# A change to a kernel

A Trainium2 kernel in raw Bass. Each change is traced through the code before it is run; then its result is given, and at the end why.

## The inputs

From the reference program:

~~~python
D_MODEL = 1024
BATCH = 1
SEQ = 256
DEPTH = 2
DEC_BATCH = 8
DEC_SEQ = 8
PAST_LEN = 1024
PAGE_SIZE = 128
D_MIX = D_MODEL
D_A = D_MIX // 2
H_A = 4
DV_A = D_A // H_A
DQK_A = DV_A // 2
D_B = D_MIX - D_A
H_B = 4
DK_B = D_B // H_B
DV_B = D_B // H_B
CONV_W = 4
CHUNK = 64
Q_BLOCK = 128
D_FF = 2816
N_EXPERTS = 8
TOP_K = 2
D_FF_E = 2816
ALPHA = (2 * DEPTH) ** 0.25
BETA_INIT = (8 * DEPTH) ** -0.25
LN_EPS = 1e-5
N_DENSE = (DEPTH + 1) // 2
N_MOE = DEPTH // 2
A_Q = 2 * H_A * DQK_A
A_K = 2 * H_A * DQK_A
A_V = H_A * DV_A
B_QKV = 3 * D_B
B_BETA = H_B
B_DECAY = H_B
B_GATE = D_B
D_IN = A_Q + A_K + A_V + B_QKV + B_BETA + B_DECAY + B_GATE
SPLIT_IDX = (A_Q, A_Q + A_K, A_Q + A_K + A_V, A_Q + A_K + A_V + B_QKV,
             A_Q + A_K + A_V + B_QKV + B_BETA, A_Q + A_K + A_V + B_QKV + B_BETA + B_DECAY)
kernel_name = 'hymba_diffattn_gdn_deepnorm_adaln_step'
~~~

The reference program's inputs, by name, type and shape:

~~~text
x_prompt: float32 [1, 256, 1024]
x_sample: float32 [8, 8, 1024]
cache_k: float32 [2, 80, 128, 4, 128]
cache_v: float32 [2, 80, 128, 4, 128]
state_conv: float32 [2, 8, 3, 1536]
state_delta: float32 [2, 8, 4, 128, 128]
page_table: int32 [8, 8]
c_prompt: float32 [1, 1024]
c_sample: float32 [8, 1024]
w_in: float32 [2, 1024, 3592]
w_out: float32 [2, 1024, 1024]
lam_params: float32 [2, 4, 64]
subln_a: float32 [2, 128]
conv_w: float32 [2, 4, 1536]
a_log: float32 [2, 4]
dt_bias: float32 [2, 4]
norm_b: float32 [2, 128]
ada_w: float32 [2, 1024, 6144]
ada_b: float32 [2, 6144]
ln1_g: float32 [2, 1024]
ln1_b: float32 [2, 1024]
ln2_g: float32 [2, 1024]
ln2_b: float32 [2, 1024]
dense_w_up: float32 [1, 1024, 5632]
dense_w_down: float32 [1, 2816, 1024]
moe_router: float32 [1, 1024, 8]
moe_router_b: float32 [1, 8]
moe_w_up: float32 [1, 8, 1024, 5632]
moe_w_down: float32 [1, 8, 2816, 1024]
~~~

## The kernel

This version passes the check below. Parts that the changes do not touch are left out, as marked.

~~~python
from contextlib import ExitStack
import math
import numpy as np
import concourse.bass as bass
from concourse import mybir
ALU = mybir.AluOpType
ACT = mybir.ActivationFunctionType
AX = mybir.AxisListType
F32 = mybir.dt.float32
I32 = mybir.dt.int32
P = 128
D = 1024
KT = D // P
SEQ = 256
NSEQ = 8
DSEQ = 8
NS = NSEQ * DSEQ
NTOK = SEQ + NS
DEPTH = 2
H = 4
DQK = 64
# ... lines 22 to 30 left out
PB = 3 + SEQ + NSEQ * (3 + DSEQ) + 1
# ... lines 32 to 37 left out
TILES = [(0, 128), (128, 128), (256, 64)]
# ... lines 39 to 55 left out
C_ID, C_TRI, C_TRIS, C_SAME, C_LEV = 0, 128, 256, 320, 384
# ... lines 57 to 61 left out
C_PAIR = C_GRP + 9
C_KQ = C_PAIR + 64
C_QV = C_KQ + 64
NC = C_QV + 8
# ... lines 66 to 73 left out
SMALL = [(32, 4), (64, 2), (128, 1)]
# ... lines 75 to 77 left out
def places(ci, cj):
    M = SMALL[cj][0]
# ... lines 80 to 134 left out
def trunk_kernel(nc, x_p, x_s, cache_k, cache_v, st_conv, st_delta, ptab, c_p, c_s, w_in, w_out, lam_p,
# ... lines 136 to 138 left out
    with ExitStack() as ctx:
# ... lines 140 to 143 left out
        ps = ctx.enter_context(nc.psum_tensor("ps", [P, 8, 512], F32))
        xT = sb("xT", [P, KT, NTOK])
        hT = sb("hT", [P, KT, NTOK])
# ... lines 147 to 149 left out
        pB = big[:, 12 * NTOK:].rearrange("p (f t) -> p f t", t=PB)
# ... lines 151 to 174 left out
        C = sb("C", [P, NC])
        onesm = sb("onesm", [P, P])
        mean1 = sb("mean1", [P, P])
        cols = sb("cols", [P, 4])
# ... lines 179 to 182 left out
        small = sb("small", [P, 128])
# ... lines 184 to 193 left out
        Sp = sb("Sp", [P, H, P])
# ... lines 195 to 210 left out
            return kring[:, n, :] if n < 4 else khome[:, n - 4, :]
        ptr = ptb[:, 0:4, :].rearrange("p a n -> p (a n)").rearrange("p (a n) -> p a n", a=2)
# ... lines 213 to 226 stand in the diff
        off[0] = 0
        hrow = cut(3 * D).rearrange("p (a n) -> p a n", a=3)
# ... lines 229 to 238 left out
        ident = C[:, C_ID:C_ID + P]
        tri = C[:, C_TRI:C_TRI + P]
        def c3(t, a):
            return t.rearrange("p (h t) -> p h t", h=H)[:, :, 0:a]
# ... lines 243 to 250 left out
        s_adE = sem("mod_rows")
# ... lines 252 to 315 left out
        s_S0 = sem("state_loaded")
        s_gG = sem("g_sums")
        s_gGc = sem("g_sums_copied")
        s_gE = sem("g_exp")
        s_gK = sem("g_kk_kq_k")
        s_gkd = sem("g_kdec")
        s_lm = sem("g_level_mask")
        s_g1 = sem("g_level_P")
        s_g1c = sem("g_level_P_copied")
        s_g2 = sem("g_level_Q")
        s_g2c = sem("g_level_updated")
        s_gR = sem("g_kS")
        s_gRc = sem("g_rT")
        s_gRt = sem("g_r_psum")
        s_gr = sem("g_r")
        s_gV = sem("g_vnew_psum")
        s_gv = sem("g_vnew")
        s_gO = sem("g_o_psum")
        s_gS = sem("g_state_psum")
        s_gSc = sem("g_state")
        s_gkm = sem("g_kdec_masked")
        s_kq = sem("g_kq_packed")
        s_kqS = sem("g_kq_states")
        s_kqc = sem("g_kq_states_copied")
        s_goa = sem("g_o_added")
        s_goq = sem("g_o_squared")
        s_gos = sem("g_o_summed")
        s_gor = sem("g_o_rstd")
        s_mB = sem("gdn_mixed")
# ... lines 345 to 388 left out
        def mods(l, half=0, gate=False):
# ... lines 390 to 543 left out
        def _(pool):
# ... lines 545 to 548 left out
            nc.gpsimd.memset(cols[:, 2:3], -0.5 * math.log(P)).then_inc(s_ones, 1)
            nc.gpsimd.memset(cols[:, 3:4], 1.0).then_inc(s_ones, 1)
# ... lines 551 to 557 left out
            for l in range(DEPTH):
                if l > 0:
                    pool.wait_ge(s_mB, 3 * l)
# ... lines 561 to 578 left out
                store(k_p[l, 0].rearrange("(a p) h d -> p a (h d)", p=P), kst[:, 0:2, :])
                store(k_s[l].rearrange("s t h d -> (s t) (h d)"), kst[0:NS, 2, :])
# ... lines 581 to 588 stand in the diff
                pool.wait_ge(s_gSc, 34 * l + 34)
                store(dl_s[l].rearrange("s h k v -> k s h v"), Ss)
# ... lines 591 to 597 left out
        def _(pe):
            mm, tr = nc.tensor.matmul, nc.tensor.transpose
# ... lines 600 to 615 left out
            def fill(n, b):
                for _ in range(n):
                    mm(ps[:, b, 0:P], onesm[:], mean1[:], start=True, stop=True)
# ... lines 619 to 698 left out
            def small_slot(ci, cj, j, i):
                M, G = SMALL[cj]
# ... lines 701 to 726 left out
            def turn_small(cj, c, i):
                M, G = SMALL[cj]
# ... lines 729 to 752 left out
            def down_small(cj, d, i):
                M, G = SMALL[cj]
# ... lines 755 to 831 left out
            def ada_rows(l, q, k, bank):
                pos = ada_pos(l, q, k)
                pe.wait_ge(*full(pos))
                for g in range(4):
                    m = mm(ps[32 * g:32 * g + 32, bank, :], siluC[:, k, :], ring[:, pos % RING, 512 * g:512 * (g + 1)],
                           start=(k == 0), stop=(k == KT - 1))
                m.then_inc(s_chunk, 1)
            def ada_turn(l, q, bank):
                pe.wait_ge(s_adE, 3 * l + q + 1)
                out = ps[:, bank, 0:144].rearrange("p (g t j) -> p g t j", g=4, t=4)
                for t in range(4):
                    m = mm(out[:, :, t, :], mrow[:, t * P:(t + 1) * P],
                           ident.rearrange("p (g j) -> p g j", g=4)[:, :, 0:9], start=True, stop=True)
                m.then_inc(s_adT, 1)
# ... lines 846 to 850 left out
            for l in range(DEPTH):
# ... lines 852 to 1030 left out
                def next_rows(ks):
                    if l == 0:
                        for k in ks:
                            ada_rows(1, 0, k, 6)
                fill(12, 7)
                pe.wait_ge(s_bt, l + 1)
# ... lines 1037 to 1045 stand in the diff
                    mm(ps[0:nt, 0, 4:8], same, gcol, start=True, stop=True)
                    for h in range(H):
                        mm(ps[:, 1, h * P:h * P + nt], gcol[:, h:h + 1].to_broadcast([nt, P]), triT, start=True, stop=True)
                    for h in range(H):
                        m = mm(ps[:, 2, h * P:h * P + nt], bcol[:, h:h + 1].to_broadcast([nt, P]), ident[0:nt, 0:nt],
                               start=True, stop=True)
                    m.then_inc(s_gG, 1)
                    kT = pB[:, 4:8, c0:c0 + nt]
                    qT = pB[:, 0:4, c0:c0 + nt]
                    for h in range(H):
                        mm(ps[0:nt, 3, h * P:h * P + nt], kT[:, h, :], kT[:, h, :], start=True, stop=True)
                    for h in range(H):
                        mm(ps[0:nt, 4, h * P:h * P + nt], kT[:, h, :], qT[:, h, :], start=True, stop=True)
                    for h in range(H):
# ... lines 1060 to 1100 stand in the diff
                            for h in range(H):
# ... lines 1102 to 1182 stand in the diff
                pe.wait_ge(s_gkd, 3 * l + 1)
# ... lines 1184 to 1199 stand in the diff
                for c in range(4):
                    w = take(POS_WO[l] + c)
# ... lines 1202 to 1236 left out
        def _(act):
# ... lines 1238 to 1248 left out
            def ln_mod(n, l, half):
# ... lines 1250 to 1252 left out
                for k in range(KT):
                    act.wait_ge(s_xn, 4 * n + k // 2 + 1)
                    A(hT[:, k, 0:SEQ], xc[:, k, 0:SEQ], ACT.Identity, scale=mod[:, l, 24 * half + 8 + k, 0:1],
                      bias=mod[:, l, 24 * half + k, 0:1]).then_inc(s_h, 1)
            def ln_post(n, l, half):
                ln_stats(n)
                for k in range(KT):
                    act.wait_ge(s_xn, 4 * n + k // 2 + 1)
                    c = 32 * half + 8 * l + k
                    A(xT[:, k, :], xc[:, k, :], ACT.Identity, scale=vecT[:, 2, c:c + 1],
                      bias=vecT[:, 2, c + 16:c + 17]).then_inc(s_lnin, 1)
# ... lines 1264 to 1276 left out
            def mod_rows(l, q, bank):
                act.wait_ge(s_chunk, ada_pos(l, q, KT - 1) + 1)
                if l or q:
                    act.wait_ge(s_adT, 3 * l + q)
                A(mrow, ps[:, bank, :], ACT.Copy).then_inc(s_adE, 1)
            ln_stats(0)
            for l in range(DEPTH):
# ... lines 1284 to 1333 left out
                for u in range(8):
# ... lines 1335 to 1337 left out
                    for m_ in range(2):
                        m = A(scb[:, u % 2, 512 * m_:512 * m_ + nk], scb[:, u % 2, 512 * m_:512 * m_ + nk], ACT.Exp,
                              bias=small[:, 100 + 4 * (u % 2) + m_:101 + 4 * (u % 2) + m_],
# ... lines 1341 to 1380 left out
                def rows_out(i, a):
                    act.wait_ge(s_sV, 2 * (NPAIR * l + i) + a + 1)
                    A(ob[:, a, :], ps[:, 7 - 2 * a, 0:P], ACT.Copy).then_inc(s_ob, 1)
                def turned_out(i):
                    act.wait_ge(s_oT, NPAIR * l + i + 1)
                    A(oA[:, :, bass.ds(SEQ + i * (2 * DSEQ), 2 * DSEQ)].rearrange("p h (a t) -> p h a t", a=2),
                      ps[:, 6, 0:64].rearrange("p (a h t) -> p h a t", a=2, h=H), ACT.Copy).then_inc(s_sO, 1)
# ... lines 1388 to 1412 left out
                def rinv_out(g):
                    act.wait_ge(s_os, H * l + g + 1)
# ... lines 1415 to 1485 stand in the diff
                    for j in range(UP):
                        act.wait_ge(s_chunk, pos + 2 * j + 1 + e * MLP_POS)
# ... lines 1488 to 1490 left out
                def pack(ci, cj, i):
                    N = places(ci, cj)[3]
                    for k in range(KT):
                        act.wait_ge(s_xeT, KT * i + k + 1)
                        A(XE[:, k, 0:N], ps[:, k, 0:N], ACT.Copy).then_inc(s_xe, 1)
# ... lines 1496 to 1506 left out
                def silu_small(cj, c, i):
                    M, G = SMALL[cj]
# ... lines 1509 to 1519 left out
                def turn_small(cj, c, i):
                    M, G = SMALL[cj]
# ... lines 1522 to 1572 left out
        def _(dve):
# ... lines 1574 to 1612 left out
            def mod_add(l, q, bank):
                dve.wait_ge(s_adT, 3 * l + q + 1)
                for h in range(2):
                    f = 16 * q + 8 * h
                    V.scalar_tensor_tensor(out=mod[:, l, f:f + 8, :], in0=ps[:, bank, 72 * h:72 * h + 72].rearrange("p (f j) -> p f j", j=9),
                                           scalar=1.0 if (q, h) in ((0, 1), (2, 0)) else 0.0,
                                           in1=vecT[:, 0, 48 * l + f:48 * l + f + 8].rearrange("p (f o) -> p f o", o=1).to_broadcast([P, 8, 9]),
                                           op0=ALU.add, op1=ALU.add).then_inc(s_modev, 1)
            ln(0)
            for l in range(DEPTH):
# ... lines 1623 to 1725 left out
                def pair(i):
# ... lines 1727 to 1734 left out
                    V.tensor_reduce(small[:, 108:109], scb[:, 0, :], AX.X, ALU.max, negate=True).then_inc(s_sM, 1)
# ... lines 1736 to 1755 left out
                V.memset(Sp[:], 0.0)
                def level_mask(T, v):
                    nt = TILES[T][1]
# ... lines 1759 to 1818 stand in the diff
                        link(V.tensor_tensor(c3(rT, nt), c3(ps[:, 1, :], nt), c3(Gb_, nt), ALU.mult))
                    link(V.tensor_tensor(c3(rT, nt), pB[:, 8:12, c0:c0 + nt], c3(rT, nt), ALU.subtract))
                    V.tensor_tensor(c3(rT, nt), c3(rT, nt), c3(bbs_, nt), ALU.mult).then_inc(s_gRc, 1)
                def prompt_state(T):
                    nt = P
                    dve.wait_ge(s_gS, 6 * l + T + 1)
# ... lines 1825 to 1838 stand in the diff
                    dve.wait_ge(s_gR, 3 * l + 3)
                    dve.wait_ge(s_gkd, 3 * l + 3)
# ... lines 1841 to 1851 stand in the diff
                            masked_keys(h + 2)
                def mix(T):
                    c0, nt = TILES[T]
                    dve.wait_ge(s_gor, 3 * l + T + 1)
                    g3 = sG[:, 0:H * nt].rearrange("p (h t) -> p h t", h=H)
                    link(V.tensor_tensor(c3(oG, nt), c3(oG, nt), g3, ALU.mult))
                    V.scalar_tensor_tensor(out=mixT[:, 4:8, c0:c0 + nt], in0=c3(oG, nt), scalar=vecT[:, 0, 98 + l:99 + l],
                                           in1=pA[:, 8:12, c0:c0 + nt], op0=ALU.mult, op1=ALU.mult).then_inc(s_mB, 1)
                prepare(0)
                prepare(1)
# ... lines 1862 to 1884 stand in the diff
                    dve.wait_ge(s_chunk, POS_WO[l] + c + 1)
# ... lines 1886 to 1924 left out
                def ff_small(cj, c, i):
                    M, G = SMALL[cj]
# ... lines 1927 to 1938 left out
                def rows(ci, cj, i):
                    M, G = SMALL[cj]
# ... lines 1941 to 2074 left out
~~~

## The check

Each version is built for the chip and then run in the instruction-level simulator with its race detector on. The run must end, and the outputs must be finite and agree with the reference within bounds. A version can fail by a data race, a semaphore race, a deadlock, NaN or inf, wrong values, a read of memory that it has not written, or a refusal by the build. The simulator fills memory that was never written with NaN and refuses most reads of bytes that still belong to an earlier tile.

## Change 1, to the kernel above

~~~diff
--- before.py
+++ after.py
@@ -213,14 +213,19 @@
         off[0] = 0
         Ss = cut(NSEQ * H * P).rearrange("p (s h v) -> p s h v", s=NSEQ, h=H)
         g4 = lambda: cut(512)
-        Gb_e, bbs, DT, LT, QK, LM, X, XT, PP, rT, rr, vn, kd, _, oG, sG = [g4() for _ in range(16)]
-        qd = hT[:, :, :].rearrange("p k t -> p (k t)")[:, 0:512]
+        Gb1, bbs1, DT, LT, QK1, X1, PP1, XT1, qd1, rT, rr, vn, kd1, s2, oG, sG = [g4() for _ in range(16)]
+        flat = hT[:, :, :].rearrange("p k t -> p (k t)")
+        qd0 = flat[:, 0:512]
+        Gb2, bbs2, QK2, XT2, qd2 = [flat[:, 512 + 256 * i:768 + 256 * i] for i in range(5)]
+        kd2, X2 = flat[:, 1792:2304], flat[:, 2304:2560]
+        LM2, PP2 = s2[:, 0:256], s2[:, 256:512]
+        LT2 = LT[:, 64:320]
         off[0] = 0
-        Gb_e1, bbs1, QK1, XT1, qd1, kd1, X1, PP1 = [g4() for _ in range(8)]
-        PREP = [(Gb_e, bbs, QK, XT, qd, kd, DT, LT, LM, X, PP), (Gb_e1, bbs1, QK1, XT1, qd1, kd1, rT, rr, vn, X1, PP1),
-                (Gb_e, bbs, QK, XT, qd, kd, DT, LT, LM, X, PP)]
-        LEVEL_BANKS = [(6, 7, 0), (1, 2, 3), (6, 7, 0)]
-        kdm = (DT, LT), (LM, X)
+        Gb0, bbs0, QK0, XT0, kd0, LM0, X0, PP0 = [g4() for _ in range(8)]
+        PREP = [(Gb0, bbs0, QK0, XT0, qd0, kd0, DT, LT, LM0, X0, PP0), (Gb1, bbs1, QK1, XT1, qd1, kd1, rT, rr, vn, X1, PP1),
+                (Gb2, bbs2, QK2, XT2, qd2, kd2, QK2, LT2, LM2, X2, PP2)]
+        LEVEL_BANKS = [(6, 7, 0), (1, 2, 3), (7, 5, 0)]
+        kdm = (DT, LT), (X1, PP1)
         base = NSEQ * H * P + 2 * 512
         kqp = region[:, base:base + H * 144].rearrange("p (h s j) -> p h s j", h=H, s=9)
         Rsb = region[:, base + 3 * 512:base + 5 * 512]
@@ -581,8 +586,7 @@
                 pool.wait_ge(s_tailc, l + 1)
                 store(cv_p[l, 0], rowb[0:3, :])
                 store(cv_s[l].rearrange("s r n -> (s r) n"), rowb[3:27, :])
-                pool.wait_ge(s_gor, 3 * l + 2)
-                pool.wait_ge(s_mB, 3 * l + 2)
+                pool.wait_ge(s_gSc, 34 * l + 1)
                 pool.dma_start(Ss, st_delta[l].rearrange("s h k v -> k s h v")).then_inc(s_S0, 16)
                 pool.wait_ge(s_gSc, 34 * l + 2)
                 store(dl_p[l, 0].rearrange("h k v -> k h v"), Sp[:])
@@ -1037,9 +1041,7 @@
                 pe.wait_ge(s_l2d, 4 * (l + 1))
                 def prepare(T):
                     c0, nt = TILES[T]
-                    smp = T == 2
-                    triT = C[0:nt, C_TRIS:C_TRIS + nt] if smp else tri
-                    same = C[0:nt, C_SAME:C_SAME + nt] if smp else onesm[:]
+                    triT, same = tri, onesm[:]
                     gcol = small[0:nt, 24 + 4 * T:28 + 4 * T]
                     bcol = small[0:nt, 36 + 4 * T:40 + 4 * T]
                     mm(ps[0:nt, 0, 0:4], triT, gcol, start=True, stop=True)
@@ -1060,41 +1062,34 @@
                         m = tr(ps[0:nt, 5, h * P:(h + 1) * P], kT[:, h, :], ident)
                     m.then_inc(s_gK, 1)
                 def levels(tiles):
-                    nt = TILES[tiles[0]][1]
-                    lev = 3 if tiles[0] == 2 else 7
-                    w = len(tiles)
-                    for v in range(lev):
+                    nt, w = P, len(tiles)
+                    for v in range(7):
                         for x, T in enumerate(tiles):
-                            i0 = 17 * l + (14 if T == 2 else 0) + w * v + x
+                            i0 = 17 * l + w * v + x
                             LM_, X_ = c3(PREP[T][8], nt), c3(PREP[T][9], nt)
                             if v == 0:
-                                X_ = ident.rearrange("p (o t) -> p o t", o=1).to_broadcast([P, H, P])[:, :, 0:nt]
-                            if T == 2:
-                                fill(2 if v else 9, 1 if v else 7)
-                            elif v == 0 and x == 1:
-                                fill(16, 7)
+                                X_ = ident.rearrange("p (o t) -> p o t", o=1).to_broadcast([P, H, P])
+                                if x == 1:
+                                    fill(16, 7)
                             pe.wait_ge(s_lm, i0 + 1)
                             if v == 0:
                                 pe.wait_ge(s_gE, 3 * l + T + 1)
                             else:
                                 pe.wait_ge(s_g2c, i0 - w + 1)
                             for h in range(H):
-                                m = mm(ps[0:nt, LEVEL_BANKS[T][0], h * P:h * P + nt], LM_[0:nt, h, :], X_[0:nt, h, :],
-                                       start=True, stop=True)
+                                m = mm(ps[:, LEVEL_BANKS[T][0], h * P:(h + 1) * P], LM_[:, h, :], X_[:, h, :], start=True, stop=True)
                             m.then_inc(s_g1, 1)
-                        if w == 2 and 1 <= v <= H:
+                        if 1 <= v <= H:
                             g = v - 1
                             pe.wait_ge(s_oq, H * l + g + 1)
                             if g >= 2:
                                 pe.wait_ge(s_or, H * l + g - 1)
                             mm(ps[:, 4 + g % 2, 0:NTOK], onesm[:], ctmp[:, g % 2, :], start=True, stop=True).then_inc(s_os, 1)
                         for x, T in enumerate(tiles if v else ()):
-                            i1 = 14 * l + (12 if T == 2 else 0) + w * (v - 1) + x
+                            i1 = 14 * l + w * (v - 1) + x
                             XT_, PP_ = c3(PREP[T][3], nt), c3(PREP[T][10], nt)
-                            if T == 2:
-                                fill(1, 1)
                             pe.wait_ge(s_g1c, i1 + 1)
-                            if v < lev - 1:
+                            if v < 6:
                                 for h in range(H):
                                     mm(ps[0:nt, LEVEL_BANKS[T][1], h * P:h * P + nt], XT_[0:nt, h, :], PP_[0:nt, h, :],
                                        start=True, stop=True)
@@ -1102,81 +1097,154 @@
                                 m = mm(ps[0:nt, LEVEL_BANKS[T][2], h * P:h * P + nt], PP_[0:nt, h, :], XT_[0:nt, h, :],
                                        start=True, stop=True)
                             m.then_inc(s_g2, 1)
-                def outputs(T):
+                nS, kS, qS = NS, pB[:, 4:8, SEQ:NTOK], pB[:, 0:4, SEQ:NTOK]
+                half = lambda b, h, n=NS: ps[0:n, b, h * NS:(h + 1) * NS]
+                def sample_gates():
+                    triT, same = C[0:NS, C_TRIS:C_TRIS + NS], C[0:NS, C_SAME:C_SAME + NS]
+                    mm(ps[0:NS, 5, 0:4], triT, small[0:NS, 32:36], start=True, stop=True)
+                    mm(ps[0:NS, 5, 4:8], same, small[0:NS, 32:36], start=True, stop=True)
+                    for h in range(H):
+                        mm(half(0, h, P), small[0:NS, 32 + h:33 + h].to_broadcast([NS, P]), triT, start=True, stop=True)
+                    for h in range(H):
+                        m = mm(half(0, H + h, P), small[0:NS, 44 + h:45 + h].to_broadcast([NS, P]), ident[0:NS, 0:NS], start=True, stop=True)
+                    m.then_inc(s_gG, 1)
+                def sample_products():
+                    for h in range(H):
+                        mm(half(7, h), kS[:, h, :], kS[:, h, :], start=True, stop=True)
+                    for h in range(H):
+                        mm(half(7, H + h), kS[:, h, :], qS[:, h, :], start=True, stop=True)
+                def sample_keys():
+                    pe.wait_ge(s_gGc, 3 * l + 3)
+                    for h in range(H):
+                        m = tr(ps[0:NS, 5, h * P:(h + 1) * P], kS[:, h, :], ident)
+                    m.then_inc(s_gK, 1)
+                def sample_level(v, which):
+                    i0, i1 = 17 * l + 14 + v, 14 * l + 12 + v - 1
+                    LM_, X_, XT_, PP_ = [c3(PREP[2][i], NS)[0:NS] for i in (8, 9, 3, 10)]
+                    if which == 1:
+                        if v == 0:
+                            X_ = ident.rearrange("p (o t) -> p o t", o=1).to_broadcast([P, H, P])[0:NS, :, 0:NS]
+                        pe.wait_ge(s_lm, i0 + 1)
+                        if v:
+                            pe.wait_ge(s_g2c, i0)
+                        for h in range(H):
+                            m = mm(ps[0:NS, 7, h * P:h * P + NS], LM_[:, h, :], X_[:, h, :], start=True, stop=True)
+                        m.then_inc(s_g1, 1)
+                        return
+                    pe.wait_ge(s_g1c, i1 + 1)
+                    if v < 2:
+                        for h in range(H):
+                            mm(ps[0:NS, 5, h * P:h * P + NS], XT_[:, h, :], PP_[:, h, :], start=True, stop=True)
+                    for h in range(H):
+                        m = mm(ps[0:NS, 0, h * P:h * P + NS], PP_[:, h, :], XT_[:, h, :], start=True, stop=True)
+                    m.then_inc(s_g2, 1)
+                def prompt_right(T):
                     c0, nt = TILES[T]
-                    n = 3 * l + T
-                    smp = T == 2
-                    Gb_, bbs_, QK_, XT_, qd_, kd_ = PREP[T][:6]
-                    kT = pB[:, 4:8, c0:c0 + nt]
-                    spare = 0
-                    rows_at = ((0, 1), (2,), (3,), (4,)) if T == 0 else ((5, 6), (7,), (), ())
-                    def between(j, n):
-                        if l == 0 and not smp:
-                            next_rows(rows_at[j])
-                            n = n if not rows_at[j] else 0
-                        fill(n, spare)
-                    if smp:
-                        fill(4, spare)
-                        pe.wait_ge(s_S0, 16 * (l + 1))
-                        pe.wait_ge(s_kq, l + 1)
-                        for h in range(H):
-                            for s in range(NSEQ):
-                                g = 32 * (s % 4)
-                                m = mm(ps[g:g + 32, 1 + s // 4, h * P:(h + 1) * P],
-                                       kqp[:, h, s:s + 2, :].rearrange("p s j -> p (s j)"), Ss[:, s, h, :], start=True, stop=True)
-                        m.then_inc(s_kqS, 1)
-                        fill(3, spare)
-                        pe.wait_ge(s_kqc, l + 1)
-                        for h in range(H):
-                            for b in range(2):
-                                m = mm(ps[:, 6, h * P + 64 * b:h * P + 64 * b + 64], Rsb[:, 512 * b + h * P:512 * b + (h + 1) * P],
-                                       C[:, C_KQ:C_KQ + 64], start=True, stop=True)
-                    else:
-                        if T == 1:
-                            pe.wait_ge(s_gSc, 34 * l + 1)
-                        for h in range(H):
-                            m = mm(ps[:, 1, h * P:h * P + nt], Sp[:, h, :], kT[:, h, :], start=True, stop=True)
+                    if T == 1:
+                        pe.wait_ge(s_gSc, 34 * l + 1)
+                    for h in range(H):
+                        m = mm(ps[:, 1, h * P:(h + 1) * P], Sp[:, h, :], pB[:, 4 + h, c0:c0 + nt], start=True, stop=True)
                     m.then_inc(s_gR, 1)
-                    if l == 0 and smp:
-                        ada_turn(1, 0, 7)
-                    between(0, 4 if smp else 7)
-                    pe.wait_ge(s_gRc, n + 1)
+                def turn_right(T):
+                    nt = TILES[T][1]
+                    pe.wait_ge(s_gRc, 3 * l + T + 1)
                     for h in range(H):
                         m = tr(ps[0:nt, 2, h * P:(h + 1) * P], c3(rT, nt)[:, h, :], ident)
                     m.then_inc(s_gRt, 1)
-                    between(1, 2)
-                    pe.wait_ge(s_gr, n + 1)
-                    for h in range(H):
-                        m = mm(ps[0:nt, 3, h * P:(h + 1) * P], c3(XT_, nt)[0:nt, h, :], c3(rr, P)[0:nt, h, :], start=True, stop=True)
+                def new_values(T):
+                    nt = TILES[T][1]
+                    pe.wait_ge(s_gr, 3 * l + T + 1)
+                    if T == 2:
+                        pe.wait_ge(s_g2c, 17 * l + 17)
+                    for h in range(H):
+                        m = mm(ps[0:nt, 3 if T == 2 else 1, h * P:(h + 1) * P], c3(PREP[T][3], nt)[0:nt, h, :], c3(rr, P)[0:nt, h, :],
+                               start=True, stop=True)
                     m.then_inc(s_gV, 1)
-                    between(2, 2)
+                def prompt_out(T):
+                    n = 3 * l + T
+                    QK_, qd_, kd_ = PREP[T][2], PREP[T][4], PREP[T][5]
                     pe.wait_ge(s_gv, n + 1)
-                    if not smp:
-                        pe.wait_ge(s_gkd, n + 1)
-                        for h in range(H):
-                            m = mm(ps[:, 5, h * P:(h + 1) * P], c3(kd_, P)[0:nt, h, :], c3(vn, P)[0:nt, h, :], start=True, stop=True)
+                    for h in range(H):
+                        m = mm(ps[:, 3, h * P:(h + 1) * P], c3(kd_, P)[:, h, :], c3(vn, P)[:, h, :], start=True, stop=True)
+                    m.then_inc(s_gS, 1)
+                    for h in range(H):
+                        mm(ps[:, 2, h * P:(h + 1) * P], c3(vn, P)[:, h, :], c3(QK_, P)[:, h, :], start=True, stop=False)
+                        m = mm(ps[:, 2, h * P:(h + 1) * P], Sp[:, h, :], c3(qd_, P)[:, h, :], start=False, stop=True)
+                    m.then_inc(s_gO, 1)
+                def norm_sum(T, b):
+                    n = H * TILES[T][1]
+                    pe.wait_ge(s_goq, 3 * l + T + 1)
+                    mm(ps[:, b, 0:n], onesm[:], sG[:, 0:n], start=True, stop=True).then_inc(s_gos, 1)
+                def meanwhile(ks, n):
+                    if l == 0:
+                        for k in ks:
+                            ada_rows(1, 0, k, 6)
+                    if l or not ks:
+                        fill(n, 6)
+                def all_outputs():
+                    prompt_right(0)
+                    sample_gates()
+                    meanwhile((0,), 2)
+                    turn_right(0)
+                    sample_products()
+                    new_values(0)
+                    sample_keys()
+                    meanwhile((1,), 2)
+                    prompt_out(0)
+                    meanwhile((2, 3), 7)
+                    prompt_right(1)
+                    norm_sum(0, 4)
+                    meanwhile((4,), 3)
+                    turn_right(1)
+                    meanwhile((5,), 2)
+                    new_values(1)
+                    meanwhile((6,), 3)
+                    prompt_out(1)
+                    pe.wait_ge(s_gE, 3 * l + 3)
+                    sample_level(0, 1)
+                    norm_sum(1, 4)
+                    sample_level(1, 1)
+                    pe.wait_ge(s_S0, 16 * (l + 1))
+                    pe.wait_ge(s_kq, l + 1)
+                    for h in range(H):
+                        for s in range(NSEQ):
+                            g = 32 * (s % 4)
+                            m = mm(ps[g:g + 32, 1 + s // 4, h * P:(h + 1) * P],
+                                   kqp[:, h, s:s + 2, :].rearrange("p s j -> p (s j)"), Ss[:, s, h, :], start=True, stop=True)
+                    m.then_inc(s_kqS, 1)
+                    sample_level(1, 2)
+                    meanwhile((7,), 3)
+                    pe.wait_ge(s_kqc, l + 1)
+                    pe.wait_ge(s_gSc, 34 * l + 2)
+                    for h in range(H):
+                        for b in range(2):
+                            m = mm(ps[:, 3, h * P + 64 * b:h * P + 64 * b + 64], Rsb[:, 512 * b + h * P:512 * b + (h + 1) * P],
+                                   C[:, C_KQ:C_KQ + 64], start=True, stop=True)
+                    m.then_inc(s_gR, 1)
+                    sample_level(2, 1)
+                    turn_right(2)
+                    sample_level(2, 2)
+                    if l == 0:
+                        ada_turn(1, 0, 7)
+                    new_values(2)
+                    fill(2, 1)
+                    n = 3 * l + 2
+                    pe.wait_ge(s_gv, n + 1)
+                    for h in range(H):
+                        m = mm(ps[:, 4, h * P:h * P + NS], c3(vn, P)[0:NS, h, :], c3(QK2, NS)[0:NS, h, :], start=True, stop=True)
+                    m.then_inc(s_gO, 1)
+                    for h in range(H):
+                        pe.wait_ge(s_gkm, H * l + h + 1)
+                        if h >= 2:
+                            pe.wait_ge(s_gSc, 34 * l + 2 + 8 * (h - 1))
+                        for s in range(NSEQ):
+                            m = mm(ps[:, (5, 2)[h % 2] + s // 4, (s % 4) * P:(s % 4 + 1) * P],
+                                   kdm[h % 2][s // 4][:, (s % 4) * P:(s % 4 + 1) * P],
+                                   c3(vn, P)[:, h, :], start=True, stop=True)
                         m.then_inc(s_gS, 1)
-                    for h in range(H):
-                        m = mm(ps[:, 4, h * P:h * P + nt], c3(vn, P)[0:nt, h, :], c3(QK_, nt)[0:nt, h, :], start=True, stop=smp)
-                        if not smp:
-                            m = mm(ps[:, 4, h * P:h * P + nt], Sp[:, h, :], c3(qd_, nt)[:, h, :], start=False, stop=True)
-                    m.then_inc(s_gO, 1)
-                    if smp:
-                        for h in range(H):
-                            pe.wait_ge(s_gkm, H * l + h + 1)
-                            if h >= 2:
-                                pe.wait_ge(s_gSc, 34 * l + 2 + 8 * (h - 1))
-                            for s in range(NSEQ):
-                                m = mm(ps[:, (5, 2)[h % 2] + s // 4, (s % 4) * P:(s % 4 + 1) * P],
-                                       kdm[h % 2][s // 4][:, (s % 4) * P:(s % 4 + 1) * P],
-                                       c3(vn, P)[:, h, :], start=True, stop=True)
-                            m.then_inc(s_gS, 1)
-                    if not smp:
-                        between(3, 4)
-                    elif l == 0:
+                    if l == 0:
                         pe.wait_ge(*mods(1))
-                    pe.wait_ge(s_goq, n + 1)
-                    mm(ps[:, 7, 0:H * nt], onesm[:], sG[:, 0:H * nt], start=True, stop=True).then_inc(s_gos, 1)
+                    norm_sum(2, 7)
                 prepare(0)
                 fill(20, 7)
                 pe.wait_ge(s_lm, 17 * l + 1)
@@ -1184,16 +1252,7 @@
                 prepare(1)
                 levels((0, 1))
                 pe.wait_ge(s_g2c, 17 * l + 14)
-                outputs(0)
-                outputs(1)
-                fill(14, 0)
-                pe.wait_ge(s_mB, 3 * l + 2)
-                if l == 0:
-                    pe.wait_ge(s_adE, 4)
-                prepare(2)
-                levels((2,))
-                pe.wait_ge(s_g2c, 17 * l + 17)
-                outputs(2)
+                all_outputs()
                 fill(10, 0)
                 pe.wait_ge(s_mB, 3 * (l + 1))
                 pe.wait_ge(s_mA, H * (l + 1))
@@ -1415,71 +1474,95 @@
                     if g >= 2:
                         act.wait_ge(s_mA, H * l + g - 1)
                     rinv(rstd[:, g % 2, :], ps[:, 4 + g % 2, 0:NTOK], 1.0 / P, None, (s_or, H * l + g)).then_inc(s_or, 1)
-                def prepare(T):
+                def decays(T):
                     c0, nt = TILES[T]
                     n = 3 * l + T
-                    Gb_, kd_, DT_ = PREP[T][0], PREP[T][5], PREP[T][6]
+                    Gb_, DT_ = PREP[T][0], PREP[T][6]
+                    G = c3(ps[:, 1, :], nt) if T < 2 else ps[:, 0, 0:256].rearrange("p (h t) -> p h t", h=H)
                     act.wait_ge(s_gG, n + 1)
                     act.wait_ge(s_gGc, n + 1)
-                    link(A(c3(Gb_, nt), c3(ps[:, 1, :], nt), ACT.Exp))
+                    link(A(c3(Gb_, nt), G, ACT.Exp))
                     link(A(c3(DT_, nt)[0:nt], c3(DT_, nt)[0:nt], ACT.Exp))
                     A(small[0:nt, 120:124], small[0:nt, 120:124], ACT.Exp).then_inc(s_gE, 1)
+                def decayed_keys(T):
+                    nt = TILES[T][1]
+                    n = 3 * l + T
                     act.wait_ge(s_gE, n + 1)
                     act.wait_ge(s_gK, n + 1)
                     for h in range(H):
-                        m = A(c3(kd_, P)[0:nt, h, :], ps[0:nt, 5, h * P:(h + 1) * P], ACT.Copy, scale=small[0:nt, 120 + h:121 + h])
+                        m = A(c3(PREP[T][5], P)[0:nt, h, :], ps[0:nt, 5, h * P:(h + 1) * P], ACT.Copy, scale=small[0:nt, 120 + h:121 + h])
                     m.then_inc(s_gkd, 1)
+                def prepare(T):
+                    decays(T)
+                    decayed_keys(T)
                 def levels(tiles):
-                    nt = TILES[tiles[0]][1]
-                    for v in range(1, 3 if tiles[0] == 2 else 7):
+                    for v in range(1, 7):
                         for x, T in enumerate(tiles):
-                            i0 = 17 * l + (14 if T == 2 else 0) + len(tiles) * v + x
-                            act.wait_ge(s_g1, i0 + 1)
-                            A(c3(PREP[T][10], nt)[0:nt], c3(ps[0:nt, LEVEL_BANKS[T][0], :], nt), ACT.Copy).then_inc(s_g1c, 1)
-                        if tiles[0] == 0 and 1 <= v <= H:
+                            act.wait_ge(s_g1, 17 * l + 2 * v + x + 1)
+                            A(PREP[T][10], ps[:, LEVEL_BANKS[T][0], :], ACT.Copy).then_inc(s_g1c, 1)
+                        if 1 <= v <= H:
                             rinv_out(v - 1)
                             if v + 1 < H:
                                 square_out(v + 1)
-                def outputs(T):
-                    c0, nt = TILES[T]
+                def sample_level(v):
+                    act.wait_ge(s_g1, 17 * l + 14 + v + 1)
+                    A(c3(PP2, NS)[0:NS], c3(ps[0:NS, 7, :], NS), ACT.Copy).then_inc(s_g1c, 1)
+                def right_rows(T):
+                    nt = TILES[T][1]
+                    act.wait_ge(s_gRt, 3 * l + T + 1)
+                    if T == 2:
+                        act.wait_ge(s_kq, l + 1)
+                        A(c3(qd2, nt).rearrange("p h (b n) -> p h b n", b=2),
+                          ps[:, 3, :].rearrange("p (h b q n) -> p h b q n", h=H, b=2, q=2)[:, :, :, 1, :], ACT.Copy)
+                    A(rr[0:nt, :], ps[0:nt, 2, :], ACT.Copy).then_inc(s_gr, 1)
+                def value_rows(T):
+                    nt = TILES[T][1]
+                    act.wait_ge(s_gV, 3 * l + T + 1)
+                    A(vn[0:nt, :], ps[0:nt, 3 if T == 2 else 1, :], ACT.Copy).then_inc(s_gv, 1)
+                def out_squares(T):
+                    nt = TILES[T][1]
                     n = 3 * l + T
-                    smp = T == 2
-                    if smp:
-                        act.wait_ge(s_kqS, l + 1)
-                        act.wait_ge(s_g2c, 17 * l + 17)
-                        A(Rsb, ps[:, 1:3, :].rearrange("p b n -> p (b n)"), ACT.Copy).then_inc(s_kqc, 1)
-                    act.wait_ge(s_gRt, n + 1)
-                    if smp:
-                        act.wait_ge(s_kq, l + 1)
-                        A(c3(qd, nt).rearrange("p h (b n) -> p h b n", b=2),
-                          ps[:, 6, :].rearrange("p (h b q n) -> p h b q n", h=H, b=2, q=2)[:, :, :, 1, :], ACT.Copy)
-                    A(rr[0:nt, :], ps[0:nt, 2, :], ACT.Copy).then_inc(s_gr, 1)
-                    act.wait_ge(s_gV, n + 1)
-                    A(vn[0:nt, :], ps[0:nt, 3, :], ACT.Copy).then_inc(s_gv, 1)
                     if T > 0:
                         act.wait_ge(s_mB, n)
-                    if smp:
+                    if T == 2:
                         act.wait_ge(s_goa, l + 1)
                     else:
                         act.wait_ge(s_gO, n + 1)
-                        link(A(c3(oG, nt), c3(ps[:, 4, :], nt), ACT.Copy))
+                        link(A(oG, ps[:, 2, :], ACT.Copy))
                     A(sG[:, 0:H * nt].rearrange("p (h t) -> p h t", h=H), c3(oG, nt), ACT.Square).then_inc(s_goq, 1)
-                    act.wait_ge(s_gos, n + 1)
-                    link(A(sG[:, 0:H * nt], ps[:, 7, 0:H * nt], ACT.Ln, scale=1.0 / P, bias=cols[:, 1:2]))
-                    A(sG[:, 0:H * nt], sG[:, 0:H * nt], ACT.Exp, scale=-0.5).then_inc(s_gor, 1)
+                def out_rstd(T):
+                    n = H * TILES[T][1]
+                    act.wait_ge(s_gos, 3 * l + T + 1)
+                    link(A(sG[:, 0:n], ps[:, 7 if T == 2 else 4, 0:n], ACT.Ln, scale=1.0 / P, bias=cols[:, 1:2]))
+                    A(sG[:, 0:n], sG[:, 0:n], ACT.Exp, scale=-0.5).then_inc(s_gor, 1)
+                def all_outputs():
+                    right_rows(0)
+                    value_rows(0)
+                    decays(2)
+                    out_squares(0)
+                    decayed_keys(2)
+                    out_rstd(0)
+                    right_rows(1)
+                    value_rows(1)
+                    out_squares(1)
+                    sample_level(1)
+                    out_rstd(1)
+                    act.wait_ge(s_kqS, l + 1)
+                    A(Rsb, ps[:, 1:3, :].rearrange("p b n -> p (b n)"), ACT.Copy).then_inc(s_kqc, 1)
+                    if l == 0:
+                        mod_rows(1, 0, 6)
+                    sample_level(2)
+                    right_rows(2)
+                    value_rows(2)
+                    out_squares(2)
+                    out_rstd(2)
                 prepare(0)
                 prepare(1)
                 square_out(0)
                 square_out(1)
                 levels((0, 1))
                 act.wait_ge(s_mA, H * (l + 1))
-                outputs(0)
-                outputs(1)
-                if l == 0:
-                    mod_rows(1, 0, 6)
-                prepare(2)
-                levels((2,))
-                outputs(2)
+                all_outputs()
                 ln_post(4 * l + 1, l, 0)
                 ln_mod(4 * l + 2, l, 1)
                 def silu(pos, e, n0, n, first):
@@ -1759,60 +1842,75 @@
                     lm = C[0:nt, C_LEV + v * P:C_LEV + v * P + nt].rearrange("p (o t) -> p o t", o=1).to_broadcast([nt, H, nt])
                     V.tensor_tensor(c3(PREP[T][8], nt)[0:nt], c3(PREP[T][7], nt)[0:nt], lm, ALU.mult).then_inc(s_lm, 1)
                 def prepare(T):
+                    decay_sums(T)
+                    first_masks(T)
+                def decay_sums(T):
+                    c0, nt = TILES[T]
+                    n = 3 * l + T
+                    bbs_, DT_ = PREP[T][1], PREP[T][6]
+                    sums, G, bb = ps[0:nt, 0, 0:8], ps[:, 1, :], c3(ps[:, 2, :], nt)
+                    if T == 2:
+                        sums, G, bb = ps[0:nt, 5, 0:8], ps[:, 0, :], ps[:, 0, 256:512].rearrange("p (h t) -> p h t", h=H)
+                    w = nt if T == 2 else P
+                    dve.wait_ge(s_gG, n + 1)
+                    if T > 0:
+                        dve.wait_ge(s_gkd, n)
+                    link(V.tensor_copy(small[0:nt, 112:120], sums))
+                    V.tensor_copy(c3(bbs_, nt), bb)
+                    for h in range(H):
+                        V.tensor_scalar(c3(DT_, nt)[0:nt, h, :], G[0:nt, h * w:h * w + nt], small[0:nt, 112 + h:113 + h], 0.0,
+                                        ALU.subtract, ALU.min)
+                    V.tensor_tensor(small[0:nt, 120:124], small[0:nt, 116:120], small[0:nt, 112:116], ALU.subtract).then_inc(s_gGc, 1)
+                def first_masks(T):
                     c0, nt = TILES[T]
                     n = 3 * l + T
                     Gb_, bbs_, QK_, XT_, qd_, kd_, DT_, LT_, LM_, X_, PP_ = PREP[T]
                     mask = (C[0:nt, C_TRIS:C_TRIS + nt] if T == 2 else tri).rearrange("p (o t) -> p o t", o=1).to_broadcast([nt, H, nt])
-                    dve.wait_ge(s_gG, n + 1)
-                    if T > 0:
-                        dve.wait_ge(s_gkd, n)
-                    link(V.tensor_copy(small[0:nt, 112:120], ps[0:nt, 0, 0:8]))
-                    V.tensor_copy(c3(bbs_, nt), c3(ps[:, 2, :], nt))
-                    for h in range(H):
-                        V.tensor_scalar(c3(DT_, nt)[0:nt, h, :], ps[0:nt, 1, h * P:h * P + nt], small[0:nt, 112 + h:113 + h], 0.0,
-                                        ALU.subtract, ALU.min)
-                    V.tensor_tensor(small[0:nt, 120:124], small[0:nt, 116:120], small[0:nt, 112:116], ALU.subtract).then_inc(s_gGc, 1)
+                    KK, KQ = c3(ps[0:nt, 3, :], nt), c3(ps[0:nt, 4, :], nt)
+                    if T == 2:
+                        KK, KQ = [ps[0:nt, 7, 256 * i:256 * i + 256].rearrange("p (h t) -> p h t", h=H) for i in range(2)]
                     dve.wait_ge(s_gE, n + 1)
                     V.tensor_tensor(c3(qd_, nt), pB[:, 0:4, c0:c0 + nt], c3(Gb_, nt), ALU.mult)
                     link(V.tensor_tensor(c3(DT_, nt)[0:nt], c3(DT_, nt)[0:nt], mask, ALU.mult))
                     dve.wait_ge(s_gK, n + 1)
-                    V.tensor_tensor(c3(QK_, nt)[0:nt], c3(ps[0:nt, 4, :], nt), c3(DT_, nt)[0:nt], ALU.mult)
-                    link(V.tensor_tensor(c3(LT_, nt)[0:nt], c3(ps[0:nt, 3, :], nt), c3(DT_, nt)[0:nt], ALU.mult))
+                    link(V.tensor_tensor(c3(LT_, nt)[0:nt], KK, c3(DT_, nt)[0:nt], ALU.mult))
+                    V.tensor_tensor(c3(QK_, nt)[0:nt], KQ, c3(DT_, nt)[0:nt], ALU.mult)
                     idb = ident[0:nt, 0:nt].rearrange("p (o t) -> p o t", o=1).to_broadcast([nt, H, nt])
                     link(V.tensor_tensor(c3(LT_, nt)[0:nt], c3(LT_, nt)[0:nt], c3(bbs_, nt)[0:nt], ALU.mult))
                     level_mask(T, 0)
                     dve.wait_ge(s_lm, 17 * l + (15 if T == 2 else T + 1))
                     V.tensor_tensor(c3(XT_, nt)[0:nt], idb, c3(LM_, nt)[0:nt], ALU.subtract)
+                def level_update(T, v, lev, i0, i1):
+                    nt = TILES[T][1]
+                    X_, XT_ = c3(PREP[T][9], nt)[0:nt], c3(PREP[T][3], nt)[0:nt]
+                    if v == 0:
+                        idb = ident[0:nt, 0:nt].rearrange("p (o t) -> p o t", o=1).to_broadcast([nt, H, nt])
+                        dve.wait_ge(s_g1, i0 + 1)
+                        V.tensor_tensor(X_, idb, c3(ps[0:nt, LEVEL_BANKS[T][0], :], nt), ALU.subtract).then_inc(s_g2c, 1)
+                        dve.wait_ge(s_g2c, i0 + 1)
+                        level_mask(T, 1)
+                        return
+                    if v + 1 < lev:
+                        dve.wait_ge(s_g1c, i1 + 1)
+                        level_mask(T, v + 1)
+                    dve.wait_ge(s_g2, i1 + 1)
+                    if v + 1 < lev:
+                        V.tensor_tensor(X_, X_, c3(ps[0:nt, LEVEL_BANKS[T][1], :], nt), ALU.subtract)
+                    V.tensor_tensor(XT_, XT_, c3(ps[0:nt, LEVEL_BANKS[T][2], :], nt), ALU.subtract).then_inc(s_g2c, 1)
                 def levels(tiles):
-                    nt = TILES[tiles[0]][1]
-                    lev = 3 if tiles[0] == 2 else 7
-                    for v in range(lev):
+                    for v in range(7):
                         for x, T in enumerate(tiles):
-                            i0 = 17 * l + (14 if T == 2 else 0) + len(tiles) * v + x
-                            i1 = 14 * l + (12 if T == 2 else 0) + len(tiles) * (v - 1) + x
-                            X_, XT_ = c3(PREP[T][9], nt)[0:nt], c3(PREP[T][3], nt)[0:nt]
-                            if v == 0:
-                                idb = ident[0:nt, 0:nt].rearrange("p (o t) -> p o t", o=1).to_broadcast([nt, H, nt])
-                                dve.wait_ge(s_g1, i0 + 1)
-                                V.tensor_tensor(X_, idb, c3(ps[0:nt, LEVEL_BANKS[T][0], :], nt), ALU.subtract).then_inc(s_g2c, 1)
-                                dve.wait_ge(s_g2c, i0 + 1)
-                                level_mask(T, 1)
-                                continue
-                            if v + 1 < lev:
-                                dve.wait_ge(s_g1c, i1 + 1)
-                                level_mask(T, v + 1)
-                            dve.wait_ge(s_g2, i1 + 1)
-                            if v + 1 < lev:
-                                V.tensor_tensor(X_, X_, c3(ps[0:nt, LEVEL_BANKS[T][1], :], nt), ALU.subtract)
-                            V.tensor_tensor(XT_, XT_, c3(ps[0:nt, LEVEL_BANKS[T][2], :], nt), ALU.subtract).then_inc(s_g2c, 1)
-                        if tiles[0] == 0 and 2 <= v <= H + 1:
+                            level_update(T, v, 7, 17 * l + 2 * v + x, 14 * l + 2 * (v - 1) + x)
+                        if 2 <= v <= H + 1:
                             mix_out(v - 2)
+                def sample_level(v):
+                    level_update(2, v, 3, 17 * l + 14 + v, 14 * l + 12 + v - 1)
                 def right_side(T):
                     c0, nt = TILES[T]
                     Gb_, bbs_ = PREP[T][:2]
                     dve.wait_ge(s_gR, 3 * l + T + 1)
                     if T == 2:
-                        kS = ps[:, 6, :].rearrange("p (h b q n) -> p h b q n", h=H, b=2, q=2)[:, :, :, 0, :]
+                        kS = ps[:, 3, :].rearrange("p (h b q n) -> p h b q n", h=H, b=2, q=2)[:, :, :, 0, :]
                         halves = lambda t: t.rearrange("p h (b n) -> p h b n", b=2)
                         link(V.tensor_tensor(halves(c3(rT, nt)), kS, halves(c3(Gb_, nt)), ALU.mult))
                     else:
@@ -1825,14 +1923,14 @@
                     dve.wait_ge(s_gO, 3 * l + T + 1)
                     for h in range(H):
                         m = V.scalar_tensor_tensor(out=Sp[:, h, :], in0=Sp[:, h, :], scalar=c3(PREP[T][0], nt)[:, h, nt - 1:nt],
-                                                   in1=ps[:, 5, h * P:(h + 1) * P], op0=ALU.mult, op1=ALU.add)
+                                                   in1=ps[:, 3, h * P:(h + 1) * P], op0=ALU.mult, op1=ALU.add)
                     m.then_inc(s_gSc, 1)
                 def sample_states():
                     nt = NS
                     def masked_keys(h):
                         for half in range(2):
                             m = V.tensor_tensor(kdm[h % 2][half].rearrange("p (s k) -> p s k", s=4),
-                                                c3(kd, P)[:, h:h + 1, :].to_broadcast([P, 4, P]),
+                                                c3(kd2, P)[:, h:h + 1, :].to_broadcast([P, 4, P]),
                                                 C[:, C_SEQM + 4 * half:C_SEQM + 4 * half + 4].rearrange("p (s o) -> p s o", o=1).to_broadcast([P, 4, P]),
                                                 ALU.mult)
                         m.then_inc(s_gkm, 1)
@@ -1841,11 +1939,13 @@
                     masked_keys(0)
                     masked_keys(1)
                     dve.wait_ge(s_gO, 3 * l + 3)
-                    V.tensor_tensor(c3(oG, nt), c3(ps[:, 4, :], nt), c3(qd, nt), ALU.add).then_inc(s_goa, 1)
+                    V.tensor_tensor(c3(oG, nt), c3(ps[:, 4, :], nt), c3(qd2, nt), ALU.add).then_inc(s_goa, 1)
+                    if l == 0:
+                        mod_add(1, 0, 7)
                     for h in range(H):
                         dve.wait_ge(s_gS, 6 * l + 3 + h)
                         for s in range(NSEQ):
-                            V.scalar_tensor_tensor(out=Ss[:, s, h, :], in0=Ss[:, s, h, :], scalar=c3(Gb_e, nt)[:, h, 8 * s + 7:8 * s + 8],
+                            V.scalar_tensor_tensor(out=Ss[:, s, h, :], in0=Ss[:, s, h, :], scalar=c3(Gb2, nt)[:, h, 8 * s + 7:8 * s + 8],
                                                    in1=ps[:, (5, 2)[h % 2] + s // 4, (s % 4) * P:(s % 4 + 1) * P], op0=ALU.mult, op1=ALU.add
                                                    ).then_inc(s_gSc, 1)
                         if h + 2 < H:
@@ -1862,23 +1962,24 @@
                 dve.wait_ge(s_out, 16 * (8 * l + 6))
                 levels((0, 1))
                 right_side(0)
+                decay_sums(2)
                 prompt_state(0)
                 right_side(1)
-                mix(0)
-                prompt_state(1)
-                mix(1)
-                prepare(2)
-                levels((2,))
+                first_masks(2)
                 kT = pB[:, 4:8, SEQ:NTOK]
-                dve.wait_ge(s_g2c, 17 * l + 17)
+                dve.wait_ge(s_g2c, 17 * l + 14)
                 V.memset(kqp[:, :, NSEQ:NSEQ + 1, :], 0.0)
                 for h in range(H):
                     V.tensor_copy(kqp[:, h, 0:NSEQ, 0:8], kT[:, h, :].rearrange("p (s t) -> p s t", t=DSEQ))
-                    m = V.tensor_copy(kqp[:, h, 0:NSEQ, 8:16], c3(qd, NS)[:, h, :].rearrange("p (s t) -> p s t", t=DSEQ))
+                    m = V.tensor_copy(kqp[:, h, 0:NSEQ, 8:16], c3(qd2, NS)[:, h, :].rearrange("p (s t) -> p s t", t=DSEQ))
                 m.then_inc(s_kq, 1)
-                if l == 0:
-                    mod_add(1, 0, 7)
+                mix(0)
+                sample_level(0)
+                prompt_state(1)
+                sample_level(1)
+                mix(1)
                 right_side(2)
+                sample_level(2)
                 sample_states()
                 mix(2)
                 for c in range(4):
~~~

### Trace

1. Hunks in order.
 - Layout: tile 0's buffers move to region 0:4096 (shared with `Ss`), tile 1's go above, and tile 2's go to `hT[512:2560]`, `s2` and `LT[64:320]`. `LEVEL_BANKS[2]` becomes (7,5,0) and `kdm` changes.
 - Pool: the `Ss` load waits only for `s_gSc >= 34l+1`.
 - PE: `prepare` and `levels` serve prompts only. Sample gates, products, keys and levels are interleaved in `all_outputs`.
 - PE tail: the `s_mB` and `s_adE` waits go.
 - ACT: split into `decays`, `decayed_keys`, `right_rows`, `value_rows`, `out_squares` and `out_rstd`.
 - DVE: `prepare` and `levels` are split, the order changes, and `mod_add` moves into `sample_states`.

2. Layout arithmetic. `hT` has 8*320 = 2560 columns. Five 256-wide pieces from 512 end at 1792, `kd2` ends at 2304 and `X2` at 2560, an exact fit. Slots above `Ss` are Gb1=0, bbs1=1, DT=2, LT=3, QK1=4, X1=5, PP1=6, XT1=7. `base` is slot 2, so `kqp` (576 columns) covers DT and `LT[0:64]`. LT2 starts at 64, so they are disjoint. `Rsb` is slots 5 and 6, that is X1 and PP1, both dead after the prompt levels. Slot 13, formerly `_`, is now `s2`. Whether unseen code uses those bytes is not printed.

3. Does the early `Ss` load overwrite live tile 0 data? `prompt_state(0)` waits `s_gS 6l+1` and `s_gO 3l+1`. PE matmuls complete in order, so XT0 (`new_values(0)`), kd0 and QK0 have been read. DVE has already read bbs0 in `right_side(0)`, and its last Gb0 read carries the `s_gSc` increment. qd0 lies in `hT`. The load waits for exactly the last reader.

4. Is tile 2's use of `QK2` as both DT and QK safe? `decay_sums(2)` writes it, ACT exponentiates it, and DVE masks it with a link. LT2 is made first, `link(V.tensor_tensor(c3(LT_...), KK, ...))`, then QK2 is overwritten elementwise. The swapped order is what makes this correct.

5. Sample gates: bank 0 holds eight 64-column groups, and G at 0:256 and beta at 256:512 match both readers. M is 128, so all partitions of Gb2 and bbs2 are written. The sums are in bank 5, columns 0:8. `sample_keys` overwrites bank 5 only after `s_gGc >= 3l+3`. ACT reads bank 0 after the same count, so it never overlaps DVE there.

6. `small[112:124]` reuse: `decay_sums(2)` waits `s_gkd >= 3l+2`, after tile 1's keys. `decayed_keys(2)` reads before any later rewrite.

7. Prompt banks.
 - T=0: right side in 1, turned in 2, values in 1 after `s_gRc`, state in 3, output in 2 after `s_gr`.
 - T=1: `prompt_right(1)` rewrites bank 1 after `s_gv 3l+1`, and `turn_right(1)` rewrites bank 2 after `norm_sum(0)` waited `s_goq 3l+1`, which follows ACT's bank 2 copy. `prompt_out(1)` rewrites bank 3 after `s_gSc 34l+1`.
 - `norm_sum(1,4)` follows `s_goq 3l+2`, which is after ACT read bank 4 in `out_rstd(0)`.

8. kd's dropped `s_gkd` wait on PE: ACT issues `decayed_keys(0)` and `(1)` before `value_rows`, and ScalarE is strict FIFO. `s_gv` therefore follows them.

9. Sample levels, counts for l=0.
 - `s_lm` reaches 14 after the prompts, then 15, 16, 17. PE waits for 15, 16, 17.
 - `s_g2c` goes 14 to 15, 16, 17; PE waits 15 before level 1 and 16 before level 2.
 - `s_g1c` goes 12 to 13, 14 and `s_g2` goes 12 to 13, 14, each matched by `i1 + 1`.
 - Bank 7 is rewritten at level 0 after `s_lm 15`, which follows both product reads. Bank 5 at level 1 follows `s_g1c 13`, after ACT's key copy.

10. `kqp` is written after `first_masks(2)`. qd2's write precedes linked instructions, so its read is ordered. PE reads under `s_kq`. The state matmuls use banks 1 and 2: `s_gv 3l+2` frees bank 1 and `s_goq 3l+2` frees bank 2.

11. Bank 3 for the KQ rearrangement: PE waits `s_kqc` and `s_gSc 34l+2`, the DVE state read. DVE reads the kS half, ACT reads the q half only after `s_gRt 3l+3`, which follows `s_gRc`. `new_values(2)` rewrites it after `s_gr`. No bank collision arises.

12. Deadlock question across the three queues. DVE `sample_level(1)` needs `s_g2` 13, which PE gives after `s_S0`, `s_kq` and the state matmuls. Pool needs only `s_gSc` 1, and `s_kq` comes before `mix(0)`. DVE `right_side(2)` needs `s_kqc`, from ACT after `out_rstd(1)`, whose sum PE issued before `sample_level(1,1)`. ACT `mod_rows` needs `ada_rows(1,0,7)`, issued before PE waits `s_kqc`. ACT `sample_level(2)` needs `s_g1` 17, issued by PE before `turn_right(2)`. DVE `sample_level(2)` follows `right_side(2)`, as PE's order wants. The waits form no cycle.

13. Bank 6 at l=0: every `meanwhile` has ks, so no fill hits the accumulation. The h=0 states use banks 5 and 6 after `ada_turn` waited `s_adE` 4. `ada_turn` in bank 7 follows `s_g1c` 14. `norm_sum(2,7)` waits `mods(1)`, after `mod_add`, which DVE reaches once `s_gO` 3 arrives; PE has issued all `s_gS` work before that wait. Bank 4 for the sample output follows `s_kqc`, which is after ACT's `out_rstd(1)`.

14. Unwritten rows: `masked_keys` reads all 128 rows of `kd2`, though ACT writes 64. Rows 64:128 hold finite values left in `hT`, written for every k, and the mask is multiplied in. `vn` rows 64:128 keep tile 1's values. `kdm` pair 0 replaces `kqp` and LT2, pair 1 replaces `Rsb`; both follow `s_gR 3l+3`, and LT2's last DVE read is earlier.

15. End of `hT` use: `ln_mod` writes it after `s_xn` from DVE, which comes after `sample_states` and `mix(2)`. Gb2, qd2 and kd2 are dead by then. Other users of `hT` and the definition of `mrow` are left out.

16. Weighing: every printed count and bank hand-over closes. The riskiest new access is the early `Ss` load over tile 0's buffers, closed by `s_gSc >= 34l+1` behind `s_gS` and `s_gO`. What remains is aliasing in unprinted lines, above all slot 13. The forecast is a pass.

Verdict before the run: it passes the check (chance of passing: 81 in 100).

### Result

The version passed the check.

## Why change 1 passed

A near version failed with a data race:

~~~text
RaceCondition: Single-core race (core 0)
READ(hT) without proper synchronization with prior op WRITE(hT) which is DVE instruction #356, but this READ is only synchronized with DVE instructions through #355.
Prior Instruction I-37751 : DVE TensorTensor wait:S[g_level_Q]>=14 out=[dt.float32@hT_set+1280:[[2560, 64], [1, 256]]] in=[dt.float32@hT_set+1280:[[2560, 64], [1, 256]], dt.float32@ps_set:[[4096, 64], [128, 4], [1, 64]]] op=AluOpType.subtract  update:S[g_level_updated]++1
[cut]
~~~

From that version to this one:

~~~diff
--- before.py
+++ after.py
@@ -1155,4 +1155,6 @@
                     nt = TILES[T][1]
                     pe.wait_ge(s_gr, 3 * l + T + 1)
+                    if T == 2:
+                        pe.wait_ge(s_g2c, 17 * l + 17)
                     for h in range(H):
                         m = mm(ps[0:nt, 3 if T == 2 else 1, h * P:(h + 1) * P], c3(PREP[T][3], nt)[0:nt, h, :], c3(rr, P)[0:nt, h, :],
~~~

The place easiest to break is tile 2's last inverse update. DVE now runs `right_side(2)` before `sample_level(2)`, so the chain `s_gRc` → `turn_right(2)` → `s_gRt` → `right_rows(2)` → `s_gr` can finish while XT2 is still being updated. The old kernel had `pe.wait_ge(s_g2c, 17 * l + 17)` before `outputs(2)`, and DVE finished `levels((2,))` before `right_side(2)`. ACT waited for the same count too.

The passing version puts `pe.wait_ge(s_g2c, 17 * l + 17)` inside `new_values(T)` for `T == 2`. The increments after the prompt levels bring `s_g2c` to 15, 16 and 17 at l=0, and only 17 follows the last XT2 subtraction.

The near version lacks exactly those two lines. Its message names a DVE subtract in place at `hT_set+1280`, after `g_level_Q` >= 14, that increments `g_level_updated`. XT2 starts at 512 + 3*256 = 1280, and 14 is level 2's `i1 + 1` at l=0. The reading instruction is cut; it is likely the `new_values(2)` matmul reading `PREP[T][3]`. The rule, that a cross-engine read needs a wait that is met only once the producer has finished, is in the Trainium skill's overview (engines synchronize only through semaphores), and the message shows it broken here.

On a chip. No chip run of this version is shown, and a pass in the simulator leaves that open.

The trace in hindsight. The forecast was right, but no step examined the deciding wait. Step 9 stops at "PE waits 15 before level 1 and 16 before level 2"; the third wait, 17 in `new_values`, is missing. Step 16's "every printed count and bank hand-over closes" therefore claims more than the trace checked: the count does close, but 17 was never examined. Its "What remains is aliasing in unprinted lines" is false for the same reason. Step 1 omits that the PE wait for `s_g2c` 17 before the outputs and ACT's wait for it are removed, and that DVE's is lowered to 14. Step 12's "Pool needs only `s_gSc` 1" and step 1's "waits only for" are false: `pool.wait_ge(s_tailc, l + 1)` stands ahead on that queue.

Step 14's "written for every k" rests on left-out lines: the printed `ln_mod` writes only columns `0:SEQ`, while `kd2` also spans sample columns. The result settles that doubt, step 2's aliasing and step 12's absence of a cycle for the simulator.

To carry over. When a right-hand side is moved ahead of the last update of the matrix it multiplies, check that the consuming matmul still comes behind a wait, direct or through another engine, that is met only once the final update has finished, since the semaphore chain through the right-hand side alone no longer covers it.
